# A change to a kernel

A Trainium2 kernel in raw Bass for eight cores. Each change is traced through the code before it is run; then its result is given, and at the end why.

## The inputs

From the reference program:

~~~python
D_MODEL = 1024
BATCH = 8
SEQ = 2048
DEPTH = 4
GRID_W = 64
CTX_LEN = 256
N_MIXERS = 3
Q_BLOCK = 128
ROPE_THETA = 10000.0
LN_EPS = 1e-5
RMS_EPS = 1e-6
NEG_INF = -1e30
A_HEADS = 8
A_KV_HEADS = 2
A_HEAD_DIM = 128
B_HEADS = 16
B_KV_HEADS = 4
B_HEAD_DIM = 64
WINDOW = 128
C_HEADS = 8
C_HEAD_DIM = 64
N_GROUPS = 4
EXPERTS_PER_GROUP = 8
EXPERT_FF = 512
TOP_K = 2
N_A = (DEPTH + 2) // 3
N_B = (DEPTH + 1) // 3
N_C = DEPTH // 3
DEEPNORM_ALPHA = (2.0 * DEPTH) ** 0.25
DEEPNORM_BETA = (8.0 * DEPTH) ** -0.25
kernel_name = 'hybrid_diffusion_backbone'
def setup_inputs(seed: int = 0) -> dict:
    key = jax.random.key(seed)
    ks = iter(jax.random.split(key, 32))
    D = D_MODEL
    def nrm(shape, scale):
        return jax.random.normal(next(ks), shape, jnp.float32) * scale
    a_qkv = (A_HEADS + 2 * A_KV_HEADS) * A_HEAD_DIM
    b_qkv = (B_HEADS + 2 * B_KV_HEADS) * B_HEAD_DIM
    c_qkv = 3 * 2 * C_HEADS * C_HEAD_DIM
    n_exp = N_GROUPS * EXPERTS_PER_GROUP
    return {
        'x': nrm((BATCH, SEQ, D), 1.0),
        'c': nrm((BATCH, D), 1.0),
        'ctx': nrm((BATCH, CTX_LEN, D), 1.0),
        'c_ctx': nrm((D,), 1.0),
        'w_mod': nrm((DEPTH, D, 6 * D), 0.5 * D ** -0.5),
        'b_mod': nrm((DEPTH, 6 * D), 0.02),
        'ln_gain': 1.0 + nrm((DEPTH, 2, D), 0.02),
        'ln_bias': nrm((DEPTH, 2, D), 0.02),
        'a_w_qkv': nrm((N_A, D, a_qkv), D ** -0.5),
        'a_q_gain': 1.0 + nrm((N_A, A_HEAD_DIM), 0.02),
        'a_k_gain': 1.0 + nrm((N_A, A_HEAD_DIM), 0.02),
        'a_w_o': nrm((N_A, A_HEADS * A_HEAD_DIM, D), DEEPNORM_BETA * (A_HEADS * A_HEAD_DIM) ** -0.5),
        'b_w_qkv': nrm((N_B, D, b_qkv), D ** -0.5),
        'b_sink': nrm((N_B, B_HEADS), 0.5),
        'b_w_o': nrm((N_B, B_HEADS * B_HEAD_DIM, D), DEEPNORM_BETA * (B_HEADS * B_HEAD_DIM) ** -0.5),
        'c_w_qkv': nrm((N_C, D, c_qkv), D ** -0.5),
        'c_lam_q1': nrm((N_C, C_HEAD_DIM), 0.1),
        'c_lam_k1': nrm((N_C, C_HEAD_DIM), 0.1),
        'c_lam_q2': nrm((N_C, C_HEAD_DIM), 0.1),
        'c_lam_k2': nrm((N_C, C_HEAD_DIM), 0.1),
        'c_subln_gain': 1.0 + nrm((N_C, 2 * C_HEAD_DIM), 0.02),
        'c_w_o': nrm((N_C, 2 * C_HEADS * C_HEAD_DIM, D), DEEPNORM_BETA * (2 * C_HEADS * C_HEAD_DIM) ** -0.5),
        'moe_w_group': nrm((DEPTH, D, N_GROUPS), D ** -0.5),
        'moe_b_group': nrm((DEPTH, N_GROUPS), 0.01),
        'moe_w_expert': nrm((DEPTH, D, n_exp), D ** -0.5),
        'moe_b_expert': nrm((DEPTH, n_exp), 0.01),
        'moe_w_gate': nrm((DEPTH, N_GROUPS, EXPERTS_PER_GROUP, D, EXPERT_FF), D ** -0.5),
        'moe_w_up': nrm((DEPTH, N_GROUPS, EXPERTS_PER_GROUP, D, EXPERT_FF), D ** -0.5),
        'moe_w_down': nrm((DEPTH, N_GROUPS, EXPERTS_PER_GROUP, EXPERT_FF, D), DEEPNORM_BETA * EXPERT_FF ** -0.5),
    }
~~~

## The kernel

This version passes the check below. Parts that the changes do not touch are left out, as marked.

~~~python
# ... lines 1 to 4 stand in the diff
import concourse.mybir as mybir
from concourse.bass_utils import run_bass_kernel_spmd
F32 = mybir.dt.float32
BF16 = mybir.dt.bfloat16
I32 = mybir.dt.int32
AF = mybir.ActivationFunctionType
ALU = mybir.AluOpType
AX = mybir.AxisListType
D = 1024
SEQ = 2048
NCTX = 256
NT = SEQ + NCTX
NTILE = NT // 128
DEPTH = 4
ALPHA = (2.0 * DEPTH) ** 0.25
# ... lines 20 to 22 left out
ST = [(0, 512), (512, 512), (1024, 512), (1536, 512), (2048, 256)]
DMA_RING = 8
RING_OF = {"conv": 3}
def ring_len(name):
# ... lines 27 to 37 stand in the diff
        self.dma = dma
        self.sig = 0
        self.dsem = None
        self.dval = 0
        self.idx = idx
        self.bg = False
class Prog:
    ENGS = ("pe", "act", "dve", "pool", "sp")
    def __init__(self, nc):
        self.nc = nc
        self.ops = []
        self.last_w = {}
        self.readers = {}
# ... lines 51 to 56 stand in the diff
            lw = self.last_w.get(b)
            if lw is not None:
                deps.add(lw)
        for b in w:
            lw = self.last_w.get(b)
            if lw is not None:
                deps.add(lw)
            for x in self.readers.get(b, ()):
                deps.add(x)
        if eng in self.bar:
            deps |= self.bar.pop(eng)
        idx = len(self.ops)
# ... lines 69 to 74 stand in the diff
            if len(h) >= rl:
                deps.add(h[-rl])
            h.append(idx)
        else:
            self.last_on[eng] = idx
        for b in r:
            self.readers.setdefault(b, []).append(idx)
        for b in w:
            self.last_w[b] = idx
            self.readers[b] = []
        self.ops.append(op)
        return idx
    def barrier(self):
        s = set(self.last_on.values())
        for h in self.dma_hist.values():
            s |= {d for d in h[-DMA_RING:] if not self.ops[d].bg}
        for e in self.ENGS:
            self.bar[e] = set(s) | self.bar.get(e, set())
    def pe(self, fn, r=(), w=()):
        return self.add("pe", fn, r, w)
    def act(self, fn, r=(), w=()):
        return self.add("act", fn, r, w)
    def dve(self, fn, r=(), w=()):
        return self.add("dve", fn, r, w)
    def pool(self, fn, r=(), w=()):
        return self.add("pool", fn, r, w)
    def dma(self, eng, fn, r=(), w=(), bg=False, ring=None):
        return self.add(eng, fn, r, w, dma=True, bg=bg, ring=ring)
    def emit(self):
        nc = self.nc
# ... lines 105 to 110 stand in the diff
                    continue
                if dop.eng == "pe" and op.eng == "pe" and not op.dma:
                    continue
                needed.add(d)
# ... lines 115 to 117 left out
        for op in ops:
            if op.dma:
                n = dcount[op.ring]
                dcount[op.ring] += 1
                rl = ring_len(op.ring)
                op.dsem = (op.ring, n % rl)
                op.dval = 16 * (n // rl + 1)
            else:
                last_compute[op.eng] = op.idx
        for e, i in last_compute.items():
            needed.add(i)
        for op in ops:
            if not op.dma and op.idx in needed:
                cnt[op.eng] += 1
                op.sig = cnt[op.eng]
        with contextlib.ExitStack() as es:
            csem = {e: es.enter_context(nc.semaphore("s_" + e)) for e in self.ENGS}
            dsem = {}
            for e in dcount:
                for k in range(min(ring_len(e), dcount[e])):
                    dsem[(e, k)] = es.enter_context(nc.semaphore("d_%s_%d" % (e, k)))
            block = es.enter_context(nc.Block())
# ... lines 140 to 168 stand in the diff
                            last = ((n - 1 - k) // rl) * rl + k
                            eng.wait_ge(dsem[(e, k)], 16 * (last // rl + 1))
            @block.tensor
            def _(eng):
                run("pe", eng)
            @block.scalar
            def _(eng):
                run("act", eng)
            @block.vector
            def _(eng):
                run("dve", eng)
            @block.gpsimd
            def _(eng):
                run("pool", eng)
            @block.sync
            def _(eng):
                run("sp", eng)
def _consts():
    ident = np.eye(128, dtype=np.float32)
    def rmat(hd):
        nf = hd // 4
        R = np.zeros((128, 128), np.float32)
# ... lines 191 to 197 left out
    def tab(hd):
# ... lines 199 to 203 left out
        out = np.zeros((2, 128, SEQ), np.float32)
        for p in range(128):
# ... lines 206 to 209 left out
            ang = (pos * inv[f]).astype(np.float32)
            out[0, p] = np.cos(ang)
            out[1, p] = np.sin(ang)
        return out
    mask = np.zeros((128, 6, 512), np.float32)
    k = np.arange(128)[:, None]
    q = np.arange(512)[None, :]
    for ri in range(6):
        rel = ri - 1
        mask[:, ri, :] = (np.abs(q - rel * 128 - k) <= 128).astype(np.float32)
    aux = np.zeros((128, 384), np.float32)
    aux[:, 0:128] = np.arange(128)[None, :]
    aux[:, 128:256] = (np.arange(128)[:, None] < np.arange(128)[None, :])
    aux[:, 256] = np.arange(128)
    aux[:, 257] = np.arange(128) - 1
    aux[:, 264:296] = 32 - np.arange(32)[None, :]
# ... lines 226 to 232 stand in the diff
    "x": [SEQ, D], "c": [D], "ctx": [NCTX, D], "c_ctx": [D],
    "w_mod": [4, D, 6 * D], "b_mod": [4, 6 * D], "ln_gain": [4, 2, D], "ln_bias": [4, 2, D],
    "a_w_qkv": [2, D, 1536], "a_q_gain": [2, 128], "a_k_gain": [2, 128], "a_w_o": [2, D, D],
    "b_w_qkv": [1, D, 1536], "b_sink": [1, 16], "b_w_o": [1, D, D],
    "c_w_qkv": [1, D, 3072], "c_lam_q1": [1, 64], "c_lam_k1": [1, 64], "c_lam_q2": [1, 64], "c_lam_k2": [1, 64],
    "c_subln_gain": [1, 128], "c_w_o": [1, D, D],
    "moe_w_group": [4, D, 4], "moe_b_group": [4, 4], "moe_w_expert": [4, D, 32], "moe_b_expert": [4, 32],
    "moe_w_gate": [4, 4, 8, D, 512], "moe_w_up": [4, 4, 8, D, 512], "moe_w_down": [4, 4, 8, 512, D],
# ... lines 241 to 243 left out
def build_nc(n_layers=DEPTH):
    nc = bass.Bass("TRN2", target_bir_lowering=False)
    I = {k: nc.dram_tensor(k, v, F32, kind="ExternalInput").ap() for k, v in INPUT_SHAPES.items()}
    out = nc.dram_tensor("out", [SEQ, D], F32, kind="ExternalOutput").ap()
    xs = nc.dram_tensor("xs_scr", [NT, D], F32, kind="Internal").ap()
    md = nc.dram_tensor("md_scr", [4, 2, 6 * D], F32, kind="Internal").ap()
    hd_ = nc.dram_tensor("h_scr", [NT, D], BF16, kind="Internal").ap()
    ys = nc.dram_tensor("y_scr", [MAXB * 128, D], F32, kind="Internal").ap()
    wc = [nc.dram_tensor("wc_scr%d" % k, [32, 128, WSLOT], BF16, kind="Internal").ap() for k in range(n_layers)]
    base = [16512]
    def alloc(name, shape, dt, off=None):
        nbytes = int(np.prod(shape[1:])) * (2 if dt == BF16 else 4)
        if off is None:
            off = base[0]
            base[0] += (nbytes + 63) // 64 * 64
        return nc.alloc_sbuf_tensor_at(name, shape, dt, offset=off)
    identF = alloc("identF", [128, 128], F32)
    ones_bf = alloc("ones_bf", [128, 128], BF16)
    identB = alloc("identB", [128, 128], BF16)
# ... lines 263 to 269 left out
    lnp = alloc("lnp", [128, 2, D], F32)
    gb = alloc("gb", [128, 2, D], F32)
    wr = alloc("wr", [128, 8, 36], F32)
    brb = alloc("brb", [128, 36], F32)
    aux = alloc("aux", [128, 384], F32)
    ltri = alloc("ltri", [128, 128], BF16)
    dest = alloc("dest", [128, 2, NTILE], I32)
    wts = alloc("wts", [128, 2, NTILE], F32)
    lst = alloc("lst", [128, MAXB], I32)
    btab = alloc("btab", [1, 68, 4], I32)
    rscr = alloc("rscr", [128, 32], F32)
# ... lines 281 to 298 stand in the diff
    wring = [alloc("wring%d" % i, [128, 8, 128], BF16, M0 + 2 * KB * i) for i in range(4)]
    w_o = alloc("w_o", [128, 8, D], BF16, M0)
    hF = [alloc("hF%d" % i, [128, D], F32, W0 + 72 * KB + 4 * KB * i) for i in range(2)]
    hB = [alloc("hB%d" % i, [128, 8, 128], BF16, W0 + 80 * KB + 2 * KB * i) for i in range(2)]
    Lall = alloc("Lall", [128, NTILE, 36], F32, M0 + 28 * KB)
    xg = [alloc("xg%d" % i, [128, D], BF16, M0 + 2 * KB * i) for i in range(4)]
# ... lines 305 to 308 left out
    yo = [alloc("yo%d" % i, [128, D], F32, M0 + 20 * KB + 4 * KB * i) for i in range(2)]
    rA = [alloc("rA%d" % i, [128, NTILE, 32], F32, M0 + 2304 * i) for i in range(6)]
    rB = [alloc("rB%d" % i, [128, NTILE], F32, M0 + 6 * 2304 + 128 * i) for i in range(16)]
    rC = [alloc("rC%d" % i, [128, 32, NTILE], F32, M0 + 16 * KB + 2304 * i) for i in range(2)]
    rI = [alloc("rI%d" % i, [128, 2, NTILE], I32, M0 + 21 * KB + 256 * i) for i in range(4)]
# ... lines 314 to 319 stand in the diff
    S = [alloc("S%d" % i, [128, 512], F32, M0 + 18 * KB + 2 * KB * i) for i in range(5)]
    hTf = alloc("hTf", [128, 8, 128], F32, M0 + 18 * KB + 2 * KB * 3)
    qz = alloc("qz", [128, 2, 512], BF16, M0 + 18 * KB + 2 * KB * 4)
    Bs = [alloc("B%d" % i, [128, 512], BF16, M0 + 28 * KB + KB * i) for i in range(4)]
    xt = [alloc("xt%d" % i, [128, D], F32, M0 + 32 * KB + 4 * KB * i) for i in range(2)]
    end = M0 + 40 * KB
    assert end <= 229344, end
    wm = [alloc("wm%d" % i, [128, 8, 512], F32, W0 + 16 * KB * i) for i in range(2)]
    m_sb = alloc("m_sb", [2, 6 * D], F32, W0 + 32 * KB)
    bm = alloc("bm", [2, 6 * D], F32, W0 + 56 * KB)
    ps = [nc.alloc_psum_tensor("ps%d" % i, [128, 512], F32) for i in range(8)]
    PS = ["ps%d" % i for i in range(8)]
    P = Prog(nc)
    P.dma("sp", lambda e: e.dma_start(out=identF[:], in_=I["k_ident"]), w=["identF"])
# ... lines 334 to 337 left out
    P.dma("sp", lambda e: e.dma_start(out=aux[:], in_=I["k_aux"]), w=["aux"])
    P.dma("pool", lambda e: e.dma_start(out=ltri[:], in_=I["k_aux"][:, 128:256]), w=["ltri"])
    P.dma("pool", lambda e: e.dma_start(out=identB[:], in_=I["k_ident"]), w=["identB"])
# ... lines 341 to 384 left out
    def layer_norm_tile(src, dst, nm_src, nm_dst):
        st6 = rscr[:, 0:12].rearrange("p (a b) -> p a b", a=2)
        mv = rscr[:, 12:14]
        for h in range(2):
            P.dve(lambda e, h=h: e.bn_stats(out=st6[:, h, :], in_=src[:, h * 512:(h + 1) * 512]), r=[nm_src], w=["st6"])
        P.dve(lambda e: e.bn_aggr(out=mv, in_=rscr[:, 0:12]), r=["st6"], w=["mv"])
        P.act(lambda e: e.activation(out=rscr[:, 14:15], in_=rscr[:, 13:14], func=AF.Ln, bias=small[:, 0:1], scale=1.0),
              r=["mv", "small"], w=["sd"])
        P.act(lambda e: e.activation(out=rscr[:, 15:16], in_=rscr[:, 14:15], func=AF.Exp, scale=-0.5), r=["sd"], w=["rstd"])
        P.dve(lambda e: e.tensor_scalar(out=rscr[:, 16:17], in0=rscr[:, 12:13], scalar1=rscr[:, 15:16], scalar2=-1.0,
                                        op0=ALU.mult, op1=ALU.mult), r=["mv", "rstd"], w=["nb"])
        P.act(lambda e: e.activation(out=dst, in_=src, func=AF.Identity, scale=rscr[:, 15:16], bias=rscr[:, 16:17]),
              r=[nm_src, "rstd", "nb"], w=[nm_dst])
        P.pool(lambda e: e.tensor_tensor(out=dst, in0=dst, in1=lnp[:, 0, :], op=ALU.mult), r=[nm_dst, "lnp"], w=[nm_dst])
        P.pool(lambda e: e.tensor_tensor(out=dst, in0=dst, in1=lnp[:, 1, :], op=ALU.add), r=[nm_dst, "lnp"], w=[nm_dst])
    def build_hT_tile(src, nm_src, t, sc_slot, sh_slot, pb2):
# ... lines 401 to 405 left out
        for c in range(8):
# ... lines 407 to 409 left out
            if c % 2 == 0:
                P.act(lambda e, pin=pin, dst=dst, c=c: e.activation(out=dst, in_=pin, func=AF.Identity,
                                                                    scale=modT[:, sc_slot, c:c + 1],
# ... lines 413 to 427 left out
    def conv_one():
        i, ex, q = cvq.pop(0)
        src = wsrc_of(i)[q][ex]
        P.dma("pool", lambda e: e.dma_start(out=wc[i][ex][:, q * 4096:(q + 1) * 4096], in_=src), w=["wc_%d_%d" % (i, ex)], bg=True, ring="conv")
# ... lines 432 to 441 left out
    def gather_tile(t):
        k = t % 4
        for q in range(2):
            P.dma("pool", lambda e, q=q: e.indirect_dma_start(
# ... lines 446 to 468 stand in the diff
    def layer(i):
        kind, jj = i % 3, i // 3
        last = (i == DEPTH - 1)
        need_ctx = not last
        n_tok_tiles = NTILE if need_ctx else 16
# ... lines 474 to 476 left out
        scale = hd ** -0.5
# ... lines 478 to 483 left out
        def p1a_a(t):
            conv_time(i, 5.0 if i == 0 else 9.0)
            s = t % 2
            if i == 0:
                src_d = I["x"][t * 128:(t + 1) * 128, :] if t < 16 else I["ctx"][(t - 16) * 128:(t - 15) * 128, :]
# ... lines 489 to 495 stand in the diff
            s = t % 2
            lat = t < 16
            build_hT_tile(xt[s][:], "xt%d" % s, t, 1 if lat else 3, 0 if lat else 2, 2 * (t % 2))
        for t in range(NTILE + 1):
            if t < NTILE:
# ... lines 501 to 504 left out
        P.dma("sp", lambda e: e.dma_start(out=cosT[:], in_=tabd[0]), w=["cosT"])
        P.dma("sp", lambda e: e.dma_start(out=sinT[:], in_=tabd[1]), w=["sinT"])
        if kind == 0:
            P.dma("sp", lambda e: e.dma_start(out=small[:, 2:3], in_=I["a_q_gain"][jj].rearrange("(p o) -> p o", o=1)), w=["small"])
            P.dma("sp", lambda e: e.dma_start(out=small[:, 3:4], in_=I["a_k_gain"][jj].rearrange("(p o) -> p o", o=1)), w=["small"])
# ... lines 510 to 513 left out
        else:
            lam_init = 0.8 - 0.6 * math.exp(-0.3 * i)
            for q_, nm in enumerate(["c_lam_q1", "c_lam_k1", "c_lam_q2", "c_lam_k2"]):
                bcast_row(lambda c0, w_, q_=q_: lamv[:, q_, c0:c0 + w_], 64, I[nm][0, :], ["lamv"])
# ... lines 518 to 521 left out
            P.act(lambda e: e.activation(out=small[:, 4:6], in_=small[:, 4:6], func=AF.Exp), r=["small"], w=["small"])
            P.dve(lambda e: e.tensor_tensor(out=small[:, 6:7], in0=small[:, 5:6], in1=small[:, 4:5], op=ALU.subtract), r=["small"], w=["small"])
            P.dve(lambda e: e.tensor_scalar(out=small[:, 6:7], in0=small[:, 6:7], scalar1=-lam_init, scalar2=None, op0=ALU.add),
                  r=["small"], w=["small"])
# ... lines 526 to 531 stand in the diff
            P.pool(lambda e: e.memset(qz[64:128, 0, :], 0.0), w=["S4"])
            P.pool(lambda e: e.memset(qz[0:64, 1, :], 0.0), w=["S4"])
        def fill_qz(src_lo, src_hi, n, rnames):
            if src_lo is not None:
                P.dve(lambda e: e.tensor_copy(out=qz[0:64, 0, 0:n], in_=src_lo), r=rnames, w=["S4"])
            if src_hi is not None:
# ... lines 538 to 622 left out
        for g in range(2):
# ... lines 624 to 651 left out
            for t in range(NTILE):
                pv, pvn = ps[6 + t % 2], PS[6 + t % 2]
# ... lines 654 to 669 left out
            def attend(q_aps, k_fn, v_fn, qnames, t0, n, kcs, out_fn, sink_h=None, kmask=None, krange=None):
                nm = len(q_aps)
# ... lines 672 to 701 left out
                def pv(ki, kc, m):
# ... lines 703 to 827 left out
        def p3_a(t):
# ... lines 829 to 833 left out
            else:
                src_d = xs[t * 128:(t + 1) * 128, :]
            P.dma("sp", lambda e, s=s, src_d=src_d: e.dma_start(out=xt[s][:], in_=src_d), r=["xs_%d" % t], w=["xt%d" % s])
# ... lines 837 to 839 left out
            for half in range(2):
                py, pyn = ps[half], PS[half]
                for c in range(8):
                    P.pe(lambda e, c=c, py=py, t=t, half=half: e.matmul(py[:], lhsT=qT[:, c, t * 128:(t + 1) * 128],
                                                                         rhs=w_o[:, c, half * 512:(half + 1) * 512],
                                                                         start=(c == 0), stop=(c == 7)),
                         r=["w_o"] + qn, w=[pyn])
# ... lines 847 to 870 stand in the diff
                  r=["hF%d" % k], w=["hB%d" % k])
            P.dma("sp", lambda e: e.dma_start(out=hd_[t * 128:(t + 1) * 128, :], in_=hB[k][:].rearrange("p c k -> p (c k)")),
                  r=["hB%d" % k], w=["hd_%d" % t])
            pb2 = 2 + 2 * k
            for c in range(8):
                pb = ps[pb2 + c // 4]
                P.pe(lambda e, c=c, pb=pb: e.transpose(out=pb[:, (c % 4) * 128:(c % 4 + 1) * 128],
                                                       in_=hF[k][:, c * 128:(c + 1) * 128], identity=identF[:]),
                     r=["hF%d" % k, "identF"], w=[PS[pb2 + c // 4]])
            P.dve(lambda e: e.tensor_copy(out=hTf[:, 0:4, :], in_=ps[pb2][:].rearrange("p (c n) -> p c n", c=4)),
                  r=[PS[pb2]], w=["hTf_0"])
            P.act(lambda e: e.activation(out=hTf[:, 4:8, :], in_=ps[pb2 + 1][:].rearrange("p (c n) -> p c n", c=4), func=AF.Identity),
                  r=[PS[pb2 + 1]], w=["hTf_1"])
            pr, prn = ps[6 + k], PS[6 + k]
# ... lines 885 to 892 stand in the diff
                p3_a(t)
            if 1 <= t < n_tok_tiles + 1:
                p3_ln(t - 1)
            if t >= 2:
                p3_b(t - 2)
        P.barrier()
# ... lines 899 to 915 stand in the diff
        R = ["rt"]
        def dv(fn, r=(), w=()):
            P.dve(fn, r=R + list(r), w=R + list(w))
        def tt(out, a, b, op, r=(), w=()):
            dv(lambda e: e.tensor_tensor(out=out, in0=a, in1=b, op=op), r, w)
        def red(out, a, op):
            dv(lambda e: e.tensor_reduce(out=out, in_=a, axis=AX.X, op=op))
# ... lines 923 to 932 left out
        tt(g2, g2, row3(aux[:, 296:300], 4), ALU.mult, r=["aux"])
        red(cm, g2, ALU.max)
        tt(g2, g2, b3(cm, 4), ALU.is_equal)
        dv(lambda e: e.tensor_scalar(out=g2, in0=g2, scalar1=-1.0, scalar2=1e30, op0=ALU.add, op1=ALU.mult))
# ... lines 937 to 942 left out
        for one, mx in ((one1, m1), (one2, m2)):
# ... lines 944 to 967 left out
        ne, nb_, cend, bb, one_, e0, e1, e2 = [x[:] for x in rE]
# ... lines 969 to 978 left out
        tt(Pre, Pre, Rk, ALU.add, r=["Rk"])
        for q, one in enumerate((one1, one2)):
# ... lines 981 to 988 left out
        dv(lambda e: e.tensor_copy(out=qf, in_=q_i))
        dv(lambda e: e.tensor_copy(out=rf, in_=r_i))
        for q in range(2):
            tk = slice(q * NTILE, q * NTILE + T)
            dv(lambda e, q=q, tk=tk: e.tensor_tensor(out=ohq[:, tk, :], in0=row3(aux[:, 0:MAXB], MAXB), in1=b3(qf[:, q, :], MAXB), op=ALU.is_equal), r=["aux"])
            dv(lambda e, q=q, tk=tk: e.tensor_scalar(out=ohx[:, tk, 0, :], in0=ohq[:, tk, :], scalar1=aux[:, 256:257], scalar2=None, op0=ALU.mult), r=["aux"])
            dv(lambda e, q=q, tk=tk: e.tensor_tensor(out=ohx[:, tk, 1, :], in0=ohq[:, tk, :], in1=b3(aux[:, 300:300 + T], MAXB), op=ALU.mult), r=["aux"])
            dv(lambda e, q=q, tk=tk: e.tensor_tensor(out=ohr[:, tk, :], in0=row3(aux[:, 0:128], 128), in1=b3(rf[:, q, :], 128), op=ALU.is_equal),
               r=["aux"], w=["oh%d" % q])
        n_ = 0
        for q in range(2):
            for t in range(T):
                P.pe(lambda e, q=q, t=t, n_=n_: e.matmul(ps[4][:, 0:2 * MAXB], lhsT=ohr[:, q * NTILE + t, :],
                                                         rhs=ohx[:, q * NTILE + t, :, :].rearrange("p a b -> p (a b)"),
# ... lines 1003 to 1005 left out
        tab = rC[1][:].rearrange("p a b -> p (a b)")
        for k, col in ((0, 256), (1, 257)):
            dv(lambda e, k=k, col=col: e.tensor_scalar(out=e0, in0=cend, scalar1=aux[:, col:col + 1], scalar2=None, op0=ALU.is_le), r=["aux"])
# ... lines 1009 to 1024 stand in the diff
                                            in1=rC[0][:].rearrange("p a b -> p (a b)")[:, 0:MAXB], op0=ALU.mult, op1=ALU.add), r=[PS[4]], w=["lst"])
        P.dve(lambda e: e.tensor_reduce(out=gsum, in_=g3, axis=AX.X, op=ALU.add), r=["gx"] + R, w=R)
        dv(lambda e: e.reciprocal(out=gsum, in_=gsum))
        dv(lambda e: e.tensor_scalar(out=B[7], in0=B[6], scalar1=1.0, scalar2=None, op0=ALU.add), r=["dx"])
        dv(lambda e: e.reciprocal(out=B[7], in_=B[7]))
# ... lines 1030 to 1032 left out
    def moe(NB, li):
        preg = {}
        i_of = [li]
        def free_vals(e, vals):
            vc = e.get_value_cache()
            for x in vals:
                h = vc.lookup(x)
                if h is not None:
                    e.free_register(h.val)
        def drop(e, v, k):
            a = v + k if k else v
            free_vals(e, ([a] if k else []) + [a * 2, a * 2 + WBASE])
        def dmm(e, out_ap, lhsT, v, k, start, stop):
            ins = e.matmul(out_ap, lhsT=lhsT, rhs=wbuf[:, bass.ds(v + k, 512)], start=start, stop=stop)
            drop(e, v, k)
            return ins
        def gath(j):
# ... lines 1050 to 1080 stand in the diff
                    def f(e, q=q, c=c, pb=pb):
                        if q == 0 and c == 0:
                            if "p" not in preg:
                                preg["p"] = [e.alloc_register("ws%d_%d" % (z, li)) for z in range(3)]
                                preg["pv"] = {}
                            r = preg["p"][j % 3]
# ... lines 1087 to 1093 stand in the diff
            P.act(lambda e: e.activation(out=sil[x][:], in_=ps[x][:], func=AF.Silu), r=[PS[x]], w=["sil%d" % x])
            P.dve(lambda e: e.tensor_tensor(out=hid[x][:], in0=sil[x][:].rearrange("p (k c) -> p c k", c=4),
                                            in1=ps[2 + x][:].rearrange("p (k c) -> p c k", c=4), op=ALU.mult),
                  r=["sil%d" % x, PS[2 + x]], w=["hid%d" % x])
        def stC(j):
            x = j % 2
            pt = ps[7][:].bitcast(BF16)
            for c in range(4):
                P.pe(lambda e, c=c: e.transpose(out=pt[:, c * 128:(c + 1) * 128], in_=hid[x][:, c, :], identity=identB[:]),
                     r=["hid%d" % x, "identB"], w=[PS[7]])
            P.dve(lambda e: e.tensor_copy(out=hidT[x][:].rearrange("p c n -> p (c n)"), in_=pt[:, 0:512]), r=[PS[7]], w=["hidT%d" % x])
        def stD(j):
            x = j % 2
            for half in range(2):
                pb, pn = ps[4 + half], PS[4 + half]
                for c in range(4):
                    def f(e, c=c, pb=pb, half=half):
                        v = preg["pv"][j % 3]
                        return dmm(e, pb[:], hidT[x][:, c, :], v, 8192 + c * 1024 + half * 512, c == 0, c == 3)
                    P.pe(f, r=["hidT%d" % x, "Bk%d" % j], w=[pn])
# ... lines 1114 to 1141 stand in the diff
    return nc
_CONSTS = None
def kernel(**inputs):
    global _CONSTS
    if _CONSTS is None:
# ... lines 1147 to 1149 left out
    for k, shp in INPUT_SHAPES.items():
        if k in ("x", "c", "ctx"):
            continue
        src = _CONSTS[k] if k.startswith("k_") else inputs[k]
        shared[k] = np.ascontiguousarray(np.asarray(src, dtype=np.float32)).reshape(shp)
    in_maps = []
    for b in range(8):
        m = dict(shared)
        m["x"] = np.ascontiguousarray(np.asarray(inputs["x"][b], dtype=np.float32))
        m["c"] = np.ascontiguousarray(np.asarray(inputs["c"][b], dtype=np.float32))
        m["ctx"] = np.ascontiguousarray(np.asarray(inputs["ctx"][b], dtype=np.float32))
        in_maps.append(m)
    res = run_bass_kernel_spmd(nc, in_maps, core_ids=list(range(8)))
    return np.stack([np.asarray(r["out"], dtype=np.float32) for r in res.results], axis=0)
~~~

## The check

Each version is built for the chip and then run in the instruction-level simulator with its race detector on. The run must end, and the outputs must be finite and agree with the reference within bounds. A version can fail by a data race, a semaphore race, a deadlock, NaN or inf, wrong values, a read of memory that it has not written, or a refusal by the build. The simulator fills memory that was never written with NaN and refuses most reads of bytes that still belong to an earlier tile. The race detector takes semaphore waits and drains, with what follows from them, as order. Queue order serves between TensorE's matmuls and transposes, except in the row-tile case below; on another engine it does not order a compute instruction's write after an earlier compute instruction's read, whatever the distance. It also counts as data races, when nothing orders them, two engines on one PSUM bank and 32-partition quadrant, reads included; two matmuls from different row tiles of one tiling mode into one bank and quadrant; and two Pool instructions in which different Q7 cores both read or both write the same 16 partitions, the cores being counted from each operand's start partition. A wait on an engine's compute instruction covers its earlier compute instructions. Most reads of SBUF or PSUM bytes last written under another tensor's name are refused, padding included.

## Change 1, to the kernel above

~~~diff
--- before.py
+++ after.py
@@ -1,4 +1,5 @@
 import contextlib
+import itertools
 import math
 import numpy as np
 import concourse.bass as bass
@@ -27,11 +28,13 @@
     return RING_OF.get(name, DMA_RING)
 MAXB = 67
 WSLOT = 12288
+NSLOT = 5
 CONV_US = 9.5
 class _Op:
-    __slots__ = ("eng", "fn", "deps", "dma", "sig", "dsem", "dval", "idx", "bg", "ring")
+    __slots__ = ("eng", "fn", "deps", "dma", "sig", "dsem", "dval", "idx", "bg", "ring", "reg")
     def __init__(self, eng, fn, deps, dma, idx, ring):
         self.ring = ring
+        self.reg = None
         self.eng = eng
         self.fn = fn
         self.deps = deps
@@ -51,6 +54,7 @@
         self.dma_hist = {}
         self.last_on = {}
         self.bar = {}
+        self.cur = None
     def add(self, eng, fn, r=(), w=(), dma=False, bg=False, ring=None):
         deps = set()
         for b in r:
@@ -69,6 +73,7 @@
         ring = ring or eng
         op = _Op(eng, fn, deps, dma, idx, ring)
         op.bg = bg
+        op.reg = self.cur
         if dma:
             h = self.dma_hist.setdefault(ring, [])
             rl = ring_len(ring)
@@ -105,6 +110,8 @@
         ops = self.ops
         needed = set()
         for op in ops:
+            if op.reg is not None:
+                needed.add(op.reg[3])
             for d in op.deps:
                 dop = ops[d]
                 if dop.dma:
@@ -140,29 +147,63 @@
             by_eng = {e: [op for op in ops if op.eng == e] for e in self.ENGS}
             def run(engname, eng):
                 waited = {}
-                for op in by_eng[engname]:
-                    for d in sorted(op.deps):
+                held = {}
+                def waits(deps, known):
+                    for d in sorted(deps):
                         dop = ops[d]
                         if dop.dma:
                             sem, val, key = dsem[dop.dsem], dop.dval, ("d",) + dop.dsem
                         else:
-                            if dop.eng == "pe" and engname == "pe" and not op.dma:
-                                continue
                             sem, val, key = csem[dop.eng], dop.sig, ("c", dop.eng)
-                        if waited.get(key, 0) >= val:
+                        if known.get(key, 0) >= val:
                             continue
-                        waited[key] = val
+                        known[key] = val
                         eng.wait_ge(sem, val)
+                def one(op, known):
+                    waits([d for d in op.deps if ops[d].dma or op.dma or not (ops[d].eng == "pe" and engname == "pe")], known)
                     ins = op.fn(eng)
                     if op.dma:
                         ins.then_inc(dsem[op.dsem], 16)
                     elif op.sig:
                         ins.then_inc(csem[engname], 1)
+                for region, grp in itertools.groupby(by_eng[engname], key=lambda o: o.reg):
+                    grp = list(grp)
+                    if region is None:
+                        for op in grp:
+                            one(op, waited)
+                        continue
+                    tag, need, ap, writer = region
+                    if held.get("tag") != tag:
+                        if "r" in held:
+                            eng.free_register(held["v"].val)
+                            eng.free_register(held["r"])
+                        held["tag"] = tag
+                        held["r"] = eng.alloc_register("nb_%s" % tag)
+                        waits([writer], waited)
+                        eng.reg_load(held["r"], ap)
+                        held["v"] = eng.snap(held["r"], min_val=0, max_val=MAXB)
+                    known = dict(waited)
+                    with eng.If(held["v"] > need):
+                        for op in grp:
+                            one(op, known)
+                    with eng.Else():
+                        sigs = [op.sig for op in grp if not op.dma and op.sig]
+                        if sigs:
+                            if sigs[0] > 1:
+                                eng.wait_ge(csem[engname], sigs[0] - 1)
+                            eng.sem_inc(csem[engname], len(sigs))
+                        for op in grp:
+                            if op.dma and not op.ring.startswith("gx"):
+                                if op.dval > 16:
+                                    eng.wait_ge(dsem[op.dsem], op.dval - 16)
+                                eng.sem_inc(dsem[op.dsem], 16)
                 if engname == "sp":
                     for e in self.ENGS:
                         if cnt[e] > 0 and e != "sp":
                             eng.wait_ge(csem[e], cnt[e])
                     for e in dcount:
+                        if e.startswith("gx"):
+                            continue
                         n = dcount[e]
                         rl = ring_len(e)
                         for k in range(min(rl, n)):
@@ -226,7 +267,7 @@
     aux[:, 296:300] = 4 - np.arange(4)[None, :]
     aux[:, 300:318] = np.arange(18)[None, :]
     aux[:, 320:338] = 128 * np.arange(18)[None, :]
-    aux[:, 340:350] = 3 * np.arange(1, 11)[None, :]
+    aux[:, 340:350] = NSLOT * np.arange(1, 11)[None, :]
     return {"k_aux": aux, "k_ident": ident, "k_rt128": rmat(128), "k_rt64": rmat(64), "k_tabA": tab(128), "k_tabB": tab(64),
             "k_mask": mask}
 INPUT_SHAPES = {
@@ -281,18 +322,20 @@
     onesF = alloc("onesF", [1, 128], F32)
     W0 = base[0]
     KB = 1024
-    acc = alloc("acc", [128, NTILE, D], F32, W0)
     kT = alloc("kT", [128, 4, NT], BF16, W0)
     Vb = alloc("Vb", [128, NTILE, 512], BF16, W0 + 18 * KB)
     maskb = alloc("maskb", [128, 6, 512], BF16, W0 + 36 * KB)
     cosT = alloc("cosT", [128, SEQ], F32, W0 + 42 * KB)
     sinT = alloc("sinT", [128, SEQ], F32, W0 + 50 * KB)
     lamv = alloc("lamv", [128, 4, 64], F32, W0 + 66 * KB)
+    zt = alloc("zt", [128, D], F32, W0 + 67 * KB)
     wv = alloc("wv", [128, 8, 512], BF16, W0 + 58 * KB)
     hT = alloc("hT", [128, 8, NT], BF16, W0 + 72 * KB)
     qT = alloc("qT", [128, 8, NT], BF16, W0 + 108 * KB)
-    wbuf = alloc("wbuf", [128, 3 * WSLOT], BF16, W0 + 72 * KB)
-    WBASE = W0 + 72 * KB
+    wbuf = alloc("wbuf", [128, NSLOT * WSLOT], BF16, W0)
+    WBASE = W0
+    cx = [alloc("cx%d" % i, [128, D], F32, W0 + 4 * KB * i) for i in range(4)]
+    xr = [alloc("xr%d" % i, [128, D], F32, W0 + 92 * KB + 4 * KB * i) for i in range(4)]
     yg = alloc("yg", [128, 4, 2, D], F32, W0 + 108 * KB)
     hrow = alloc("hrow", [128, 2, D], F32, W0 + 84 * KB)
     M0 = W0 + 144 * KB
@@ -314,6 +357,7 @@
     rE = [alloc("rE%d" % i, [128, 32], F32, M0 + 22 * KB + 128 * i) for i in range(8)]
     bM = alloc("bM", [128, NTILE, 32], BF16, M0 + 23 * KB)
     rG = alloc("rG", [128, 5, NTILE, 4], F32, M0 + 24 * KB + 512)
+    assert NSLOT * WSLOT * 2 <= 120 * KB
     ohr = alloc("ohr", [128, 2 * NTILE, 128], BF16, W0 + 120 * KB)
     ohq = alloc("ohq", [128, 2 * NTILE, MAXB], BF16, W0 + 120 * KB + 9216)
     ohx = alloc("ohx", [128, 2 * NTILE, 2, MAXB], BF16, W0 + 120 * KB + 9216 + 4864)
@@ -446,23 +490,27 @@
                 out=yg[:, k, q, :], out_offset=None, in_=ys,
                 in_offset=bass.IndirectOffsetOnAxis(ap=dest[:, q, t:t + 1], axis=0)),
                 r=["dest"] + ["ys_%d" % b for b in range(nblk[0])], w=["yg%d" % k])
+    def load_x1(t):
+        P.dma("sp", lambda e: e.dma_start(out=cx[t % 4][:], in_=xs[t * 128:(t + 1) * 128, :]), r=["xs_%d" % t], w=["cx%d" % (t % 4)])
     def combine_tile(t):
         k = t % 4
         row = 0 if t < 16 else 1
         if t == 0:
             for u in range(3):
                 gather_tile(u)
+                load_x1(u)
         if t + 3 < comb_tiles[0]:
             gather_tile(t + 3)
+            load_x1(t + 3)
         y0, y1 = yg[:, k, 0, :], yg[:, k, 1, :]
-        nm = "yg%d" % k
+        nm, xn = "yg%d" % k, "cx%d" % k
         P.dve(lambda e: e.tensor_scalar(out=y0, in0=y0, scalar1=wts[:, 0, t:t + 1], scalar2=None, op0=ALU.mult),
               r=[nm, "wts"], w=[nm])
         P.dve(lambda e: e.scalar_tensor_tensor(out=y0, in0=y1, scalar=wts[:, 1, t:t + 1], in1=y0, op0=ALU.mult, op1=ALU.add),
               r=[nm, "wts"], w=[nm])
         P.dve(lambda e: e.tensor_tensor(out=y0, in0=y0, in1=gb[:, row, :], op=ALU.mult), r=[nm, "gb"], w=[nm])
-        P.dve(lambda e: e.tensor_tensor(out=acc[:, t, :], in0=acc[:, t, :], in1=y0, op=ALU.add),
-              r=[nm, "acc_%d" % t], w=["acc_%d" % t])
+        P.dve(lambda e: e.scalar_tensor_tensor(out=cx[k][:], in0=cx[k][:], scalar=ALPHA, in1=y0, op0=ALU.mult, op1=ALU.add),
+              r=[nm, xn], w=[xn])
     comb_tiles = [0]
     P.dve(lambda e: e.memset(small[:, 0:1], LN_EPS), w=["small"])
     P.dve(lambda e: e.memset(small[:, 1:2], RMS_EPS), w=["small"])
@@ -489,7 +537,7 @@
                 P.dma("sp", lambda e, s=s, src_d=src_d: e.dma_start(out=xt[s][:], in_=src_d), w=["xt%d" % s])
             else:
                 combine_tile(t)
-                layer_norm_tile(acc[:, t, :], xt[s][:], "acc_%d" % t, "xt%d" % s)
+                layer_norm_tile(cx[t % 4][:], xt[s][:], "cx%d" % (t % 4), "xt%d" % s)
                 P.dma("sp", lambda e, s=s, t=t: e.dma_start(out=xs[t * 128:(t + 1) * 128, :], in_=xt[s][:]),
                       r=["xt%d" % s], w=["xs_%d" % t])
         def p1a_b(t):
@@ -526,6 +574,10 @@
             P.dma("sp", lambda e: e.dma_start(out=small[:, 7:8], in_=I["c_subln_gain"][0].rearrange("(p o) -> p o", o=1)), w=["small"])
             P.dve(lambda e: e.tensor_scalar(out=small[:, 7:8], in0=small[:, 7:8], scalar1=1.0 - lam_init, scalar2=None, op0=ALU.mult),
                   r=["small"], w=["small"])
+        if i == 0:
+            P.pool(lambda e: e.memset(zt[:], 0.0), w=["zt"])
+            for b in range(32, MAXB):
+                P.dma("sp", lambda e, b=b: e.dma_start(out=ys[b * 128:(b + 1) * 128, :], in_=zt[:]), r=["zt"], w=["ys_%d" % b])
         sidx = [0]
         bidx = [0]
         if kind != 0:
@@ -847,24 +899,30 @@
                 tb, tbn = S[half], "S%d" % half
                 P.dve(lambda e, tb=tb, py=py, half=half, lat=lat: e.tensor_tensor(out=tb[:], in0=py[:], in1=gb[:, 0 if lat else 1, half * 512:(half + 1) * 512],
                                                                                    op=ALU.mult), r=[pyn, "gb"], w=[tbn])
-                P.dve(lambda e, tb=tb, t=t, half=half, s=s: e.scalar_tensor_tensor(out=acc[:, t, half * 512:(half + 1) * 512],
+                P.dve(lambda e, tb=tb, t=t, half=half, s=s: e.scalar_tensor_tensor(out=xr[t % 4][:, half * 512:(half + 1) * 512],
                                                                                     in0=xt[s][:, half * 512:(half + 1) * 512], scalar=ALPHA,
                                                                                     in1=tb[:], op0=ALU.mult, op1=ALU.add),
-                      r=[tbn, "xt%d" % s], w=["acc_%d" % t])
+                      r=[tbn, "xt%d" % s], w=["xr%d" % (t % 4)])
         def p3_ln(t):
-            layer_norm_tile(acc[:, t, :], acc[:, t, :], "acc_%d" % t, "acc_%d" % t)
+            nm = "xr%d" % (t % 4)
+            layer_norm_tile(xr[t % 4][:], xr[t % 4][:], nm, nm)
+            P.dma("sp", lambda e: e.dma_start(out=xs[t * 128:(t + 1) * 128, :], in_=xr[t % 4][:]), r=[nm], w=["xs_%d" % t])
         def load_hrow(row):
             for q, v in ((0, 4), (1, 3)):
                 P.dma("sp", lambda e, q=q, v=v: e.dma_start(
                     out=hrow[:, q, :], in_=md[i][row, v * D:(v + 1) * D].rearrange("(o n) -> o n", o=1).broadcast_to([128, D])),
                     r=["md%d" % i], w=["hrow"])
+        def load_static(ex):
+            P.dma("sp", lambda e: e.dma_start(out=wbuf[:, ex * WSLOT:(ex + 1) * WSLOT], in_=wc[i][ex]), r=["wc_%d_%d" % (i, ex)], w=["Ws%d" % ex], bg=True, ring="wld")
         load_hrow(0)
+        for ex in range(3):
+            load_static(ex)
         def p3_b(t):
             k = t % 2
             if t == 16:
                 load_hrow(1)
-            P.dve(lambda e: e.scalar_tensor_tensor(out=hF[k][:], in0=hrow[:, 0, :], scalar=1.0, in1=acc[:, t, :], op0=ALU.add, op1=ALU.mult),
-                  r=["hrow", "acc_%d" % t], w=["hF%d" % k])
+            P.dve(lambda e: e.scalar_tensor_tensor(out=hF[k][:], in0=hrow[:, 0, :], scalar=1.0, in1=xr[t % 4][:], op0=ALU.add, op1=ALU.mult),
+                  r=["hrow", "xr%d" % (t % 4)], w=["hF%d" % k])
             P.dve(lambda e: e.tensor_tensor(out=hF[k][:], in0=hF[k][:], in1=hrow[:, 1, :], op=ALU.add),
                   r=["hrow", "hF%d" % k], w=["hF%d" % k])
             P.act(lambda e: e.activation(out=hB[k][:], in_=hF[k][:].rearrange("p (k c) -> p c k", c=8), func=AF.Identity),
@@ -885,8 +943,6 @@
             for c in range(8):
                 P.pe(lambda e, c=c, pr=pr: e.matmul(pr[:, 0:36], lhsT=hTf[:, c, :], rhs=wr[:, c, :], start=(c == 0), stop=(c == 7)),
                      r=["hTf_%d" % (c // 4), "wr"], w=[prn])
-            P.act(lambda e: e.activation(out=acc[:, t, :], in_=acc[:, t, :], func=AF.Identity, scale=ALPHA),
-                  r=["acc_%d" % t], w=["acc_%d" % t])
             P.dve(lambda e: e.tensor_tensor(out=Lall[:, t, :], in0=pr[:, 0:36], in1=brb[:], op=ALU.add), r=[prn, "brb"], w=["Lall"])
         for t in range(n_tok_tiles + 2):
             if t < n_tok_tiles:
@@ -899,17 +955,15 @@
         NB = MAXB if need_ctx else 63
         nblk[0] = NB
         comb_tiles[0] = n_tok_tiles
-        def load_static(ex):
-            P.dma("sp", lambda e: e.dma_start(out=wbuf[:, ex * WSLOT:(ex + 1) * WSLOT], in_=wc[i][ex]), r=["wc_%d_%d" % (i, ex)], w=["Ws%d" % ex], bg=True, ring="wld")
         conv_flush(i)
-        load_static(0)
-        load_static(1)
+        load_static(3)
+        load_static(4)
         load_gate(i, 5)
         load_ln(i, 1)
         route(n_tok_tiles, NB)
-        load_static(2)
         moe(NB, i)
         P.barrier()
+    btw = [None]
     def route(T, NB):
         A = [x[:, 0:T, :] for x in rA]
         B = [x[:, 0:T] for x in rB]
@@ -1009,16 +1063,17 @@
             red(tab[:, k:k + 1], e0, ALU.add)
         dv(lambda e: e.tensor_scalar(out=tab[:, 0:2], in0=tab[:, 0:2], scalar1=31.0, scalar2=None, op0=ALU.min))
         tt(tab[:, 4:5], tab[:, 0:1], tab[:, 1:2], ALU.is_gt)
-        dv(lambda e: e.tensor_scalar(out=tab[:, 5:6], in0=tab[:, 0:1], scalar1=3.0, scalar2=None, op0=ALU.is_ge))
+        dv(lambda e: e.tensor_scalar(out=tab[:, 5:6], in0=tab[:, 0:1], scalar1=float(NSLOT), scalar2=None, op0=ALU.is_ge))
         tt(tab[:, 1:2], tab[:, 4:5], tab[:, 5:6], ALU.mult)
         dv(lambda e: e.tensor_scalar(out=tab[:, 8:18], in0=aux[:, 340:350], scalar1=tab[:, 0:1], scalar2=None, op0=ALU.is_le), r=["aux"])
         red(tab[:, 6:7], tab[:, 8:18], ALU.add)
-        dv(lambda e: e.scalar_tensor_tensor(out=tab[:, 2:3], in0=tab[:, 6:7], scalar=-3.0, in1=tab[:, 0:1], op0=ALU.mult, op1=ALU.add))
+        dv(lambda e: e.scalar_tensor_tensor(out=tab[:, 2:3], in0=tab[:, 6:7], scalar=-float(NSLOT), in1=tab[:, 0:1], op0=ALU.mult, op1=ALU.add))
         dv(lambda e: e.tensor_scalar(out=tab[:, 2:3], in0=tab[:, 2:3], scalar1=float(WSLOT), scalar2=None, op0=ALU.mult), w=["tab"])
-        for k in range(3):
+        dv(lambda e: e.tensor_copy(out=tab[:, 3:4], in_=cend[:, 31:32]), w=["tab"])
+        for k in range(4):
             P.pe(lambda e, k=k: e.matmul(ps[5][0:1, k * 128:(k + 1) * 128], lhsT=tab[:, k:k + 1], rhs=identF[:], start=True, stop=True),
                  r=["tab", "identF"], w=[PS[5]])
-        P.act(lambda e: e.activation(out=btab[0:1, :, 0:3].rearrange("o b k -> o k b"), in_=ps[5][0:1, 0:384].rearrange("o (k b) -> o k b", k=3)[:, :, 0:68],
+        btw[0] = P.act(lambda e: e.activation(out=btab[0:1, :, 0:4].rearrange("o b k -> o k b"), in_=ps[5][0:1, 0:512].rearrange("o (k b) -> o k b", k=4)[:, :, 0:68],
                                      func=AF.Identity), r=[PS[5]], w=["btab"])
         dv(lambda e: e.tensor_copy(out=rC[0][:].rearrange("p a b -> p (a b)")[:, 0:MAXB], in_=ps[4][:, 0:MAXB]), r=[PS[4]])
         dv(lambda e: e.scalar_tensor_tensor(out=lst[:], in0=ps[4][:, MAXB:2 * MAXB], scalar=128.0,
@@ -1050,31 +1105,31 @@
             k = j % 4
             P.dma("pool", lambda e: e.indirect_dma_start(out=xg[k][:], out_offset=None, in_=hd_,
                                                          in_offset=bass.IndirectOffsetOnAxis(ap=lst[:, j:j + 1], axis=0)),
-                  r=["lst"] + ["hd_%d" % t for t in range(comb_tiles[0])], w=["xg%d" % k])
+                  r=["lst"] + ["hd_%d" % t for t in range(comb_tiles[0])], w=["xg%d_%d" % (li, k)], bg=True, ring="gx%d" % li)
         def wload(j):
             def go(e):
                 if "r" not in preg:
                     preg["r"] = [e.alloc_register("wl%d_%d" % (z, li)) for z in range(3)]
                 e.reg_load(preg["r"], btab[0:1, j, 0:3])
                 ve, vf, vs = (e.snap(preg["r"][0], min_val=0, max_val=31), e.snap(preg["r"][1], min_val=0, max_val=1),
-                              e.snap(preg["r"][2], min_val=0, max_val=2 * WSLOT))
+                              e.snap(preg["r"][2], min_val=0, max_val=(NSLOT - 1) * WSLOT))
                 src = wc[li][bass.ds(ve, 1)].rearrange("o p n -> (o p) n")
                 ins = e.dma_start(out=wbuf[:, bass.ds(vs, WSLOT)], in_=src, cond=vf)
                 drop(e, vs, 0)
                 x = src.offset
                 free_vals(e, [x, x * vf, x * vf + vf, x * vf + vf + -1, (x * vf + vf + -1) * 2, ve, vf, vs])
                 return ins
-            P.dma("sp", go, r=["btab"] + ["wc_%d_%d" % (li, ex) for ex in range(32)], w=["Wt%d" % j, "Bk%d" % (j - 3)], bg=True, ring="wld")
+            P.dma("sp", go, r=["btab"] + ["wc_%d_%d" % (li, ex) for ex in range(32)], w=["Wt%d" % j, "Bk%d" % (j - NSLOT)], bg=True, ring="wld")
         def stA(j):
             k, x = j % 4, j % 2
             for c in range(8):
                 P.pe(lambda e, c=c: e.transpose(out=ps[6][:].bitcast(BF16)[:, c * 128:(c + 1) * 128], in_=xg[k][:, c * 128:(c + 1) * 128], identity=identB[:]),
-                     r=["xg%d" % k, "identB"], w=[PS[6]])
+                     r=["xg%d_%d" % (li, k), "identB"], w=[PS[6]])
             src = ps[6][:].bitcast(BF16)
             P.act(lambda e: e.activation(out=xT[x][:].rearrange("p c n -> p (c n)"), in_=src, func=AF.Identity), r=[PS[6]], w=["xT%d" % x])
         def stB(j):
             x = j % 2
-            deps = ["Ws0"] + (["Ws1", "Ws2"] if j >= 1 else []) + (["Wt%d" % j] if j >= 3 else [])
+            deps = ["Ws%d" % ex for ex in range(min(j + 1, NSLOT))] + (["Wt%d" % j] if j >= NSLOT else [])
             for q in range(2):
                 pb, pn = ps[2 * q + x], PS[2 * q + x]
                 for c in range(8):
@@ -1087,7 +1142,7 @@
                             if j % 3 in preg["pv"]:
                                 e.free_register(preg["pv"][j % 3].val)
                             e.reg_load(r, btab[0:1, j, 2:3])
-                            preg["pv"][j % 3] = e.snap(r, min_val=0, max_val=2 * WSLOT)
+                            preg["pv"][j % 3] = e.snap(r, min_val=0, max_val=(NSLOT - 1) * WSLOT)
                         v = preg["pv"][j % 3]
                         return dmm(e, pb[:], xT[x][:, c, :], v, q * 4096 + c * 512, c == 0, c == 7)
                     P.pe(f, r=["xT%d" % x, "btab", "Bk%d" % j] + deps, w=[pn])
@@ -1114,28 +1169,33 @@
             P.act(lambda e: e.activation(out=yo[x][:, 0:512], in_=ps[4][:], func=AF.Identity), r=[PS[4]], w=["yo%d_0" % x])
             P.dve(lambda e: e.tensor_copy(out=yo[x][:, 512:1024], in_=ps[5][:]), r=[PS[5]], w=["yo%d_1" % x])
             P.dma("sp", lambda e: e.dma_start(out=ys[j * 128:(j + 1) * 128, :], in_=yo[x][:]), r=["yo%d_0" % x, "yo%d_1" % x], w=["ys_%d" % j])
+        minb = 2 * comb_tiles[0]
+        def at(blk, fn):
+            P.cur = (str(li), blk, btab[0:1, 0, 3:4], btw[0]) if blk >= minb else None
+            fn(blk)
         for j in range(4):
-            gath(j)
-        stA(0)
+            at(j, gath)
+        at(0, stA)
         for j in range(NB + 1):
             if j >= 1:
-                stC(j - 1)
+                at(j - 1, stC)
             if j + 1 < NB:
-                stA(j + 1)
+                at(j + 1, stA)
             if j < NB:
-                stB(j)
+                at(j, stB)
             if j >= 1:
-                stD(j - 1)
-            if 1 <= j and j + 2 < NB:
-                wload(j + 2)
+                at(j - 1, stD)
+            if 1 <= j and j - 1 + NSLOT < NB:
+                at(j - 1 + NSLOT, wload)
             if j + 4 < NB:
-                gath(j + 4)
+                at(j + 4, gath)
+        P.cur = None
     for i_ in range(n_layers):
         layer(i_)
     for t in range(16):
         s = t % 2
         combine_tile(t)
-        layer_norm_tile(acc[:, t, :], xt[s][:], "acc_%d" % t, "xt%d" % s)
+        layer_norm_tile(cx[t % 4][:], xt[s][:], "cx%d" % (t % 4), "xt%d" % s)
         P.dma("sp", lambda e, s=s, t=t: e.dma_start(out=out[t * 128:(t + 1) * 128, :], in_=xt[s][:]), r=["xt%d" % s], w=["out_%d" % t])
     with nc.allow_non_contiguous_dma(reason="small per-partition parameter loads"):
         P.emit()
~~~

### Trace

1. Hunks in order.
- Imports gain `itertools`; `NSLOT = 5`; `_Op.reg` and `Prog.cur` are added, and `add` stores `op.reg = self.cur`.
- `emit` marks `op.reg[3]` as needed and splits waiting into `waits` and `one`. Grouped ops with a region are wrapped in `eng.If(held["v"] > need)` with an `Else` that raises semaphores. Rings starting with `gx` are left out of that Else and out of SP's final waits.
- `aux[340:350]` becomes multiples of 5.
- `acc` goes. `zt`, `cx` (4 x 4 KB at W0) and `xr` (4 x 4 KB at W0+92 KB) come, and `wbuf` is 5 slots at W0.
- Combine loads x1 from `xs` into `cx`. Layer 0 zeroes `ys` blocks 32..66.
- p3 writes `xr` and stores it to `xs`. Static weight slots 0..2 load early, 3 and 4 after the barrier.
- Route puts `cend[31]` in table column 3, so 4 matmuls now write `ps[5][0:1, 0:512]`.
- MoE: gathers go to ring `gx<layer>` with bg and names `xg<layer>_<k>`, `wload` runs 5 ahead, and `at` sets the region for blocks >= `2 * comb_tiles[0]`.

2. Space. `wbuf` takes 5 x 12288 x 2 = 122880 bytes = 120 KB, so W0..W0+120 KB. `ohr` begins at W0+120 KB; `ohr`, `ohq` and `ohx` need 9216 + 4824 + 9648 bytes, under 24 KB. `end = M0 + 40*KB` does not move. No space fault.

3. p3 overlays. `hF` is 72..80 KB, `hB` 80..84, `hrow` 84..92, `xr` 92..108, `qT` 108..144: disjoint. Is an `xr` slot reused too early? Tile 4 writes `xr0`, and the name `xr0` carries the readers p3_b(0) and the store of tile 0. The dependency walk adds both, so this closes.

4. Static slots 0..2 (0..72 KB) cover `kT`, `Vb`, `maskb`, `cosT` and `zt`, with names unrelated to `Ws0..2`. Whether a barrier stands between the last attention read and these loads depends on lines 703 to 827, which are left out. The loads also precede `conv_flush(i)`; how many conversions were issued by then is partly unseen. Neither can be decided from the print.
Slots 3 and 4 come after the `P.barrier()` that ends p3. That barrier covers the last PE, ACT and DVE ops and the last 8 SP transfers, with older ones chained by `h[-rl]`. Closed.

5. Combine. `xs_t` is written by p3_ln's store and read by `load_x1` through `r=["xs_%d" % t]`. Next, p1a's store to `xs_t` depends on that reader. The sum ALPHA*x1 + y equals the old pre-scaled `acc` plus y. `cx` at 0..16 KB replaces slot 0, whose PE readers end before MoE's closing barrier. The last layer stores 16 tiles and the final loop loads 16. Values agree.

6. Route table. `cend[:, 31:32]` is the total block count. The bank holds 4 x 128 fp32 = 2 KB, exactly one bank. `btab` has 4 columns, and the copy writes 0:4. Each engine waits for `btw[0]` before `reg_load`, and `needed.add(op.reg[3])` gives that op a signal. Closed.

7. Block counts. Layer 0 has 18 x 128 tokens with two experts each: 4608 assignments, 36 full blocks plus at most 31 for rounding. `minb = 36`, so blocks 0..35 are unconditional and 36..66 conditional. All 67 run only if the 32 rounded-up counts sum to 67. With random routing each expert wastes about half a block, giving about 52. Blocks from the middle fifties up are skipped.

8. Else path for compute. For a skipped PE group, `eng.wait_ge(csem[engname], sigs[0] - 1)` holds until earlier instructions have signalled, then `sem_inc(len(sigs))` brings the counter to the value a run would have reached. The barrier's waits on PE, ACT and DVE are met. The `known` copy keeps waits made inside the If out of later code. The suspicion of a missing count closes for compute.

9. Else path for DMAs. `ys` stores (ring `sp`) and `wload` (ring `wld`) satisfy `not op.ring.startswith("gx")`, so they wait for `dval - 16` and add 16. Skipped gathers add nothing. Who waits on a gather? Inside MoE, stA(j) waits through `xg<li>_<k>`, gather j+4 through the same name, and gather j+8 through `h[-rl]`. If a later block runs, all earlier ones ran, so these waits are met. The barrier ignores gathers because `bg` is true.

10. Do other names lead to a gather? Its reads are `r=["lst"] + ["hd_%d" % t ...]`. `add` runs `self.readers.setdefault(b, []).append(idx)` for each, whether or not the op has a region. So after layer 0 `readers["hd_0"]` holds all 67 gathers, and so does `readers["lst"]`.
The next writer of `hd_0` is layer 1's p3_b(0): `P.dma("sp", ... hd_[t*128:...] ..., w=["hd_%d" % t])`. `add` executes `for x in self.readers.get(b, ()): deps.add(x)`, taking in gathers 36..66.

11. Does `emit` drop them? `one` keeps every `d` with `ops[d].dma`. `waits` then takes `dsem[dop.dsem], dop.dval`, and only an already known value avoids the wait. For gather 66 the ring is `gx0`, n = 66, rl = 8: slot 66 % 8 = 2, dval = 16*(66//8 + 1) = 144. SP knows nothing of the `gx0` semaphores, since only stA and Pool wait on them, so `wait_ge(gx0 slot 2, 144)` is emitted.
If 52 blocks run, slot 2 receives gathers 2, 10, 18, 26, 34, 42 and 50: 7 x 16 = 112. Gathers 58 and 66 are skipped. Each layer has its own ring name, so layer 1's gathers raise `gx1` and never `gx0`. SP waits at 144 for ever.

12. Could the count be spared by chance? Only if every gather up to 66 ran, which needs 67 blocks. The same wait would also meet layer 1's DVE write of `lst` (`w=["lst"]`). SP stops at the first `hd_0` store, and later SP loads for `xt` and `hrow` never issue, so p3 starves.

13. Remaining places. Skipped `ys` blocks >= 32 have the zero fill from layer 0, and blocks below 32 always run. `zt` at 67..71 KB meets neither `lamv` nor `hT`. `wload(j)` writes name `Bk(j-5)`, matching five slots; table column 2 counts modulo 5 through `aux[340:350]`; `stB(j)` waits on `Wt j` from 5 on. The stC and stD groups of the last block are adjacent on PE, and run correctly merged or separate. How the builder treats values snapped inside an If is not shown.

14. Weighing. Unseen are the order of early static loads against attention reads and the builder's register handling inside If; both are only possible faults. The unmet wait follows from printed lines on every schedule as soon as any layer 0 block is skipped, which the data makes practically sure. The kernel is expected to get through layer 0 and stop in layer 1's p3, with SP waiting on a `gx0` semaphore that skipped gathers never raise.

Verdict before the run: it deadlocks (chance of passing: 5 in 100).

### Result

The version deadlocked.

~~~text
DeadlockException: Deadlock detected!
simulate(): machine quiescent with 5 timeline(s) still parked — deadlock:
  The program has branches, so an instruction said to be still to come may never run.
  Core 0: SP is stuck at I-127862 (EventSemaphore): d_gx0_2 (Sem134) is 96 and must be >= 112. PL I-116888 (DMACopy, kernel.py:1106) would have added 16, but PL has gone past it and it hasn't run.
  Core 0: PE is stuck at I-21833 (EventSemaphore, just before kernel.py:935): s_dve (Sem102) is 1658 and must be >= 1667. DVE I-104674 (TensorScalarPtr, kernel.py:902) would add 1, but comes 2 instructions after I-104672, where DVE is stuck; 2957 more instructions would add to it.
  Core 0: DVE is stuck at I-104672 (EventSemaphore, just before kernel.py:902): d_sp_1 (Sem106) is 656 and must be >= 672. SP I-127883 (DMACopy, kernel.py:888) would add 16, but comes 21 instructions after I-127862, where SP is stuck; 76 more instructions would add to it.
  Core 0: ACT is stuck at I-81725 (EventSemaphore, just before kernel.py:435): s_dve (Sem102) is 1658 and must be >= 1664. DVE I-104674 (TensorScalarPtr, kernel.py:902) would add 1, but comes 2 instructions after I-104672, where DVE is stuck; 2957 more instructions would add to it.
  Core 0: PL is stuck at I-118143 (EventSemaphore, just before kernel.py:442): s_act (Sem101) is 2209 and must be >= 2212. ACT I-81726 (Activation, kernel.py:435) would add 1, but comes 1 instruction after I-81725, where ACT is stuck; 3940 more instructions would add to it.
~~~

## Trying a fix

Steps 10 to 12 found it: SP wants 112 on `d_gx0_2`, gather 50's count, but holds 96. Skipped gathers must leave no reader edges on `hd_*` or `lst`; `stA` and MoE's closing barrier already order the gathers that run, so the `gx` exemption can stay.

~~~diff
--- before.py
+++ after.py
@@ -83,6 +83,7 @@
         else:
             self.last_on[eng] = idx
-        for b in r:
-            self.readers.setdefault(b, []).append(idx)
+        if op.reg is None or not ring.startswith("gx"):
+            for b in r:
+                self.readers.setdefault(b, []).append(idx)
         for b in w:
             self.last_w[b] = idx
~~~

Later `hd_*` and `lst` writers no longer name conditional gathers. A gather that runs is awaited by its `stA` on PE, and the closing barrier makes SP and DVE wait for PE, so write-after-read order stays. The risk is a dropped edge that the barrier does not replace, or a fault in layers 1 to 3 hidden so far, such as early static loads meeting unfinished conversions. Layer 0 passed the same path, so passing is more likely. Chance of passing: 77 in 100.

The patched version passed the check.

The passing run confirms that dropping the conditional gathers' reader edges clears the wait, and that the simulator finds no race without them. It says nothing of a chip, as the patched version was not run on one. This cures the fault and gives up no part of the change. "Skipped gathers must leave no reader edges" is too strong: leaving out, in `emit`, the waits that come from those edges would do too.

## Why change 1 failed

The rule comes from the code: an unconditional wait may not count on an increment that a branch can skip, unless the other side of the branch, or other code that still runs, supplies the count. Before the change no gather stood under a branch, so each one raised its semaphore and the waits that later writers of `hd_*` and `lst` took from `readers` were always met. A chip would hang too once layer 0 skips a block: in the printed code only that layer's gathers raise the `gx0` semaphores, and the Trainium skill on hangs lists unsatisfiable semaphore waits as a cause.

The trace in hindsight. The forecast was right, by the real cause. Steps 10 and 11 decided it, with step 9 showing that the Else leaves gathers out.

Step 11, "SP waits at 144 for ever": false. `sorted(deps)` puts the wait for the first skipped gather, gather 50 here, ahead of the one for gather 66, so SP stops there and never reaches 144.

Step 13, "Skipped `ys` blocks >= 32 have the zero fill from layer 0": false for a block that ran in an earlier layer and is skipped in a later one, which still holds the earlier layer's rows. The run did not fail there.

Step 4 rested on left-out lines, and the end of step 13 on builder behaviour that is not shown. The patched version keeps the early static loads and the branch code and passes, so the check finds no fault in either.

To carry over. When instructions are moved under a runtime branch whose skipped side omits their semaphore increments, list every name they read as well as write, and check that no instruction that still runs when they are skipped inherits a wait on them: as a later writer of those names, as a reader of what they write, or through a barrier, a ring or a final wait.
